# A change to a kernel

A Trainium2 kernel in Tile. Each change is traced through the code before it is run; then its result is given, and at the end why.

## The inputs

From the reference program:

~~~python
D_MODEL = 1024
BATCH = 1
SEQ = 1024
DEPTH = 1
DEC_BATCH = 1
DEC_SEQ = 512
PAST_LEN = 128
HEAD_DIM = 128
N_Q_HEADS = 8
N_KV_HEADS = 2
GROUP = N_Q_HEADS // N_KV_HEADS
Q_WIDTH = N_Q_HEADS * HEAD_DIM
KV_WIDTH = N_KV_HEADS * HEAD_DIM
WINDOW = 128
BLOCK = 128
ROT_DIM = HEAD_DIM // 4
ROPE_THETA = 500000.0
NEG_BIG = -1e30
LRU_WIDTH = 1280
LRU_BLOCKS = 10
LRU_BLOCK_DIM = LRU_WIDTH // LRU_BLOCKS
CONV_WIDTH = 4
CONV_PAD_LEFT = 2
LRU_C = 8.0
N_DIRS = 2
D_FF = ((8 * D_MODEL // 3 + 255) // 256) * 256
EPS = 1e-6
IN_WIDTH = Q_WIDTH + 2 * KV_WIDTH + 2 * LRU_WIDTH + 2 * D_MODEL
kernel_name = "hybrid_swa_rglru_parallel_encoder"
_drawn_inputs = setup_inputs
def setup_inputs(seed: int = 0) -> dict:
    key = jax.random.key(seed)
    ks = jax.random.split(key, 24)
    f32 = jnp.float32
    def nrm(k, shape, fan_in):
        return jax.random.normal(k, shape, f32) * (fan_in ** -0.5)
    def gain(k):
        return 1.0 + 0.05 * jax.random.normal(k, (DEPTH, D_MODEL), f32)
    a0 = jax.random.uniform(ks[12], (DEPTH, N_DIRS, LRU_WIDTH), f32, 0.9, 0.999)
    sig = a0 ** (1.0 / LRU_C)
    lam = jnp.log(sig) - jnp.log1p(-sig)
    return {
        "x_prompt": jax.random.normal(ks[0], (BATCH, SEQ, D_MODEL), f32),
        "x_sample": jax.random.normal(ks[1], (DEC_BATCH, DEC_SEQ, D_MODEL), f32),
        "norm_mix_pre": gain(ks[2]),
        "w_in": nrm(ks[3], (DEPTH, D_MODEL, IN_WIDTH), D_MODEL),
        "attn_sink": 0.5 * jax.random.normal(ks[4], (DEPTH, N_Q_HEADS), f32),
        "conv_w": nrm(ks[5], (DEPTH, CONV_WIDTH, LRU_WIDTH), CONV_WIDTH),
        "conv_b": 0.02 * jax.random.normal(ks[6], (DEPTH, LRU_WIDTH), f32),
        "lru_w_a": nrm(ks[7], (DEPTH, N_DIRS, LRU_BLOCKS, LRU_BLOCK_DIM, LRU_BLOCK_DIM), LRU_BLOCK_DIM),
        "lru_b_a": 0.02 * jax.random.normal(ks[8], (DEPTH, N_DIRS, LRU_WIDTH), f32),
        "lru_w_i": nrm(ks[9], (DEPTH, N_DIRS, LRU_BLOCKS, LRU_BLOCK_DIM, LRU_BLOCK_DIM), LRU_BLOCK_DIM),
        "lru_b_i": 0.02 * jax.random.normal(ks[10], (DEPTH, N_DIRS, LRU_WIDTH), f32),
        "lru_lambda": lam,
        "w_attn_proj": nrm(ks[13], (DEPTH, Q_WIDTH, D_MODEL), Q_WIDTH),
        "w_rec_proj": nrm(ks[14], (DEPTH, LRU_WIDTH, D_MODEL), LRU_WIDTH),
        "w_out": nrm(ks[15], (DEPTH, D_MODEL, D_MODEL), D_MODEL),
        "norm_mix_post": gain(ks[16]),
        "norm_ffn_pre": gain(ks[17]),
        "w_ffn_in": nrm(ks[18], (DEPTH, D_MODEL, 2 * D_FF), D_MODEL),
        "w_ffn_out": nrm(ks[19], (DEPTH, D_FF, D_MODEL), D_FF),
        "norm_ffn_post": gain(ks[20]),
    }
def setup_inputs(seed=0):
    import zlib
    import numpy as np
    out = dict(_drawn_inputs(seed))
    spreads = {}
    factors = {'attn_sink': 8.0, 'lru_b_a': 8.0, 'lru_b_i': 8.0}
    for name, (base, spread) in spreads.items():
        noise = np.random.default_rng([zlib.crc32(name.encode()), seed]).standard_normal(out[name].shape)
        drawn = base * np.exp(spread * noise) if base else spread * noise
        out[name] = __import__('jax').numpy.asarray(drawn.astype(out[name].dtype))
    for name, factor in factors.items():
        out[name] = (out[name] * factor).astype(out[name].dtype)
    return out
~~~

## The kernel

This version passes the check below.

~~~python
from contextlib import ExitStack
import numpy as np
import concourse.bass as bass
import concourse.tile as tile
from concourse import mybir
from concourse._compat import with_exitstack
F32 = mybir.dt.float32
F32R = mybir.dt.float32r
I32 = mybir.dt.int32
AF = mybir.ActivationFunctionType
ALU = mybir.AluOpType
PSUM = bass.MemoryType.PSUM
DRAM = bass.MemoryType.DRAM
D = 1024
KD = 8
T = 1536
CH = 512
SEQS = ((0, 1024), (1024, 512))
NB = 12
HD = 128
NQ = 8
NKV = 2
GRP = 4
NL = 10
FF = 2816
KF = 22
EPS = 1e-6
SCALE = 1.0 / float(np.sqrt(128.0))
NEG = -1e30
BLK_SEQ = [(0, 8)] * 8 + [(8, 12)] * 4
O_CONVW, O_CONVB, O_BA, O_BI, O_LAM = 0, 40, 50, 70, 90
O_NPRE, O_NPOST, O_NFFN, O_NFPOST, O_SINK = 110, 118, 126, 134, 142
NPAR = 150
LN2_HI = 0.693145751953125
LN2_LO = 1.42860682030941723212e-06
LOG2E = 1.4426950408889634
@with_exitstack
def layer(ctx, tc, xT, par, w_z, w_v, w_g, w_pa, w_pr, w_o, w_fi, w_fo, rope, cst, yT):
    nc = tc.nc
    pe, act, dve, pool, sp = nc.tensor, nc.scalar, nc.vector, nc.gpsimd, nc.sync
    ctx.enter_context(tc.manual_schedule())
    def f32(ap):
        return ap.bitcast(F32)
    dram = ctx.enter_context(tc.tile_pool(name="dram", bufs=1, space=DRAM))
    qsp = [dram.tile([128, T], F32, name=f"qsp{h}", tag=f"qsp{h}") for h in range(NQ)]
    ksp = [dram.tile([128, T], F32, name=f"ksp{h}", tag=f"ksp{h}") for h in range(NKV)]
    vsp = dram.tile([128, NB, 256], F32, name="vsp", tag="vsp")
    rsp = [dram.tile([128, T], F32, name=f"rsp{h}", tag=f"rsp{h}") for h in range(NL)]
    gsp = [dram.tile([128, T], F32, name=f"gsp{h}", tag=f"gsp{h}") for h in range(16)]
    asp = [dram.tile([128, T], F32, name=f"asp{h}", tag=f"asp{h}") for h in range(NQ)]
    const = ctx.enter_context(tc.tile_pool(name="const", bufs=1))
    P_ = const.tile([128, NPAR], F32, name="par")
    sp.dma_start(P_, par)
    cs = const.tile([128, 512], F32, name="cst")
    ident = cs[:, 0:128]
    mask = cs[:, 128:512]
    ones = const.tile([128, 128], F32, name="ones")
    dve.memset(ones, 1.0)
    lru = const.tile([128, 4, 20], F32, name="lru")
    negc, halfc = lru[:, 0, :], lru[:, 1, :]
    eps_t = const.tile([128, 1], F32, name="eps_t")
    dve.memset(eps_t, EPS)
    def rstd_from(ps, out, t1, n):
        act.activation(out[:, :n], ps[:, :n], AF.Abs_reciprocal_sqrt, bias=eps_t, scale=1.0 / D)
        dve.tensor_scalar(out=t1[:, n:2 * n], in0=ps[:, :n], scalar1=-0.5 / D, scalar2=-0.5 * EPS,
                          op0=ALU.mult, op1=ALU.add)
        dve.tensor_tensor(out=t1[:, :n], in0=out[:, :n], in1=out[:, :n], op=ALU.mult)
        dve.tensor_tensor(out=t1[:, :n], in0=t1[:, :n], in1=t1[:, n:2 * n], op=ALU.mult)
        dve.scalar_tensor_tensor(out=out[:, :n], in0=t1[:, :n], scalar=1.5, in1=out[:, :n],
                                 op0=ALU.add, op1=ALU.mult)
    def softplus_const(pl):
        def t(nm):
            return pl.tile([128, 20], F32, name=nm)
        ay, kf, f, e, w, w2, p, r = (t(x) for x in ("ay", "kf", "fr", "ee", "ww", "w2", "pp", "rr"))
        ki = pl.tile([128, 20], I32, name="ki")
        lam = P_[:, O_LAM:O_LAM + 20]
        dve.tensor_scalar(out=ay, in0=lam, scalar1=-1.0, scalar2=None, op0=ALU.mult)
        dve.tensor_tensor(out=ay, in0=ay, in1=lam, op=ALU.max)
        dve.tensor_scalar(out=ay, in0=ay, scalar1=87.0, scalar2=None, op0=ALU.min)
        dve.tensor_scalar(out=kf, in0=ay, scalar1=LOG2E, scalar2=None, op0=ALU.mult)
        dve.tensor_copy(ki, kf)
        dve.tensor_copy(kf, ki)
        dve.tensor_scalar(out=f, in0=kf, scalar1=LN2_HI, scalar2=None, op0=ALU.mult)
        dve.tensor_tensor(out=f, in0=f, in1=ay, op=ALU.subtract)
        dve.scalar_tensor_tensor(out=f, in0=kf, scalar=LN2_LO, in1=f, op0=ALU.mult, op1=ALU.add)
        fact = [1.0]
        for j in range(1, 12):
            fact.append(fact[-1] * j)
        dve.tensor_scalar(out=p, in0=f, scalar1=1.0 / fact[11], scalar2=1.0 / fact[10],
                          op0=ALU.mult, op1=ALU.add)
        for j in range(9, -1, -1):
            dve.tensor_tensor(out=p, in0=p, in1=f, op=ALU.mult)
            dve.tensor_scalar(out=p, in0=p, scalar1=1.0 / fact[j], scalar2=None, op0=ALU.add)
        dve.tensor_scalar(out=kf, in0=kf, scalar1=-8388608.0, scalar2=127.0 * 8388608.0,
                          op0=ALU.mult, op1=ALU.add)
        dve.tensor_copy(ki, kf)
        dve.tensor_tensor(out=e, in0=p, in1=ki.bitcast(F32), op=ALU.mult)
        dve.tensor_scalar(out=w, in0=e, scalar1=2.0, scalar2=None, op0=ALU.add)
        dve.reciprocal(w, w)
        dve.tensor_tensor(out=w, in0=w, in1=e, op=ALU.mult)
        dve.tensor_tensor(out=w2, in0=w, in1=w, op=ALU.mult)
        dve.tensor_scalar(out=p, in0=w2, scalar1=1.0 / 19.0, scalar2=1.0 / 17.0,
                          op0=ALU.mult, op1=ALU.add)
        for j in (15.0, 13.0, 11.0, 9.0, 7.0, 5.0, 3.0):
            dve.tensor_tensor(out=p, in0=p, in1=w2, op=ALU.mult)
            dve.tensor_scalar(out=p, in0=p, scalar1=1.0 / j, scalar2=None, op0=ALU.add)
        dve.tensor_tensor(out=p, in0=p, in1=w2, op=ALU.mult)
        dve.tensor_tensor(out=p, in0=p, in1=w, op=ALU.mult)
        dve.tensor_tensor(out=p, in0=p, in1=w, op=ALU.add)
        dve.tensor_scalar(out=r, in0=lam, scalar1=-1.0, scalar2=0.0, op0=ALU.mult, op1=ALU.max)
        dve.scalar_tensor_tensor(out=r, in0=p, scalar=2.0, in1=r, op0=ALU.mult, op1=ALU.add)
        dve.tensor_scalar(out=negc, in0=r, scalar1=-8.0, scalar2=None, op0=ALU.mult)
        dve.tensor_scalar(out=halfc, in0=r, scalar1=4.0, scalar2=None, op0=ALU.mult)
    wp = ctx.enter_context(tc.tile_pool(name="wp", bufs=1))
    sides = {}
    def wpair(nm):
        t = wp.tile([128, 2, 1024], F32R, name=nm, tag="w", bufs=3)
        return t[:, 0, :], t[:, 1, :]
    def split(x, hi, lo, eng):
        act.activation(hi, x, AF.Copy)
        eng.tensor_tensor(out=lo, in0=x, in1=f32(hi), op=ALU.subtract)
    class Stream:
        def __init__(self, specs):
            self.specs, self.raws, self.hls = specs, {}, {}
            self.nl = self.ns = self.i = 0
        def load_to(self, j):
            while self.nl < min(j, len(self.specs)):
                src = self.specs[self.nl][0]
                n = src.shape[1]
                r = wp.tile([128, 1024], F32, name=f"wr{self.nl}", tag="wraw", bufs=3)
                sp.dma_start(r[:, :n], src)
                self.raws[self.nl] = r[:, :n]
                self.nl += 1
        def split_to(self, j):
            while self.ns < min(j, len(self.specs)):
                self.load_to(self.ns + 1)
                _, alloc, eng = self.specs[self.ns]
                x = self.raws.pop(self.ns)
                n = x.shape[1]
                hi, lo = alloc(f"w{self.ns}")
                split(x, hi[:, :n], lo[:, :n], eng)
                self.hls[self.ns] = (hi, lo)
                self.ns += 1
        def next(self, ls=2):
            self.split_to(self.i + 1)
            w = self.hls.pop(self.i)
            self.i += 1
            self.ahead(ls)
            return w
        def ahead(self, ls=2):
            self.split_to(self.i + ls)
            self.load_to(self.ns + 3)
    def mm3(ps, ws, rhs, start=True, stop=True):
        for _ in mm3_steps(ps, ws, rhs, start, stop):
            pass
    def mm3_steps(ps, ws, rhs, start=True, stop=True):
        n = len(ws)
        for k, (wh, wl) in enumerate(ws):
            xh, xl = rhs[k]
            pe.matmul(ps, wh, xh, start=start and k == 0, stop=False)
            pe.matmul(ps, wh, xl, start=False, stop=False)
            pe.matmul(ps, wl, xh, start=False, stop=stop and k == n - 1)
            yield
    def wk(w, nk=8, m=128):
        return [(w[0][:, k * m:(k + 1) * m], w[1][:, k * m:(k + 1) * m]) for k in range(nk)]
    ZK, ZQ, ZRX, ZRG, ZGA = 0, 2, 10, 20, 30
    NHALF = 4
    cpools = {}
    def unit(nm, tag="u1"):
        return cpools[tag].tile([128, 2, CH], F32R, name=nm, tag=tag)
    def upair(nm):
        return [unit(f"{nm}{x}").rearrange("p a b -> p (a b)") for x in "hl"]
    def bpair(nm):
        t = b0.tile([128, 2, 1024], F32R, name=nm, tag="bw", bufs=1)
        return t[:, 0, :], t[:, 1, :]
    specs = [(w_v[j], wpair, pool) for j in range(2)] + [(w_z[ZK], wpair, pool), (w_z[ZK + 1], bpair, pool)]
    specs += [(w_z[ZQ + j], wpair, pool) for j in range(NQ)]
    for n in range(NL):
        specs += [(w_z[ZRX + n], wpair, pool), (w_z[ZRG + n], wpair, pool), (w_g[n], wpair, pool)]
    specs += [(w_z[ZGA + j], wpair, pool) for j in range(16)]
    for c in range(3):
        for m in range(0, KD, 4):
            specs += [(w_pa[m + i], wpair, pool) for i in range(4)]
            for i in range(4):
                specs += [(w_pr[m + i, :, 0:1024], wpair, pool), (w_pr[m + i, :, 1024:1280], wpair, pool)]
        specs += [(w_o[m], wpair if m < 3 else upair, dve) for m in range(KD)]
        for j in range(KF):
            specs += [(w_fi[j], upair if 2 <= j < NHALF else wpair, pool),
                      (w_fi[KF + j], upair if 1 <= j < NHALF else wpair, pool)]
        for m in range(KD):
            specs += [(w_fo[m, :, 0:1024], wpair, pool), (w_fo[m, :, 1024:2048], wpair, pool),
                      (w_fo[m, :, 2048:2816], wpair, pool)]
    ws = Stream(specs)
    hp_cm = tc.tile_pool(name="hp", bufs=1, side="right")
    hp = hp_cm.__enter__()
    H = [[hp.tile([128, 2, CH], F32R, name=f"h{k}_{c}") for k in range(KD)] for c in range(3)]
    def hs(c, lo=0, hi=CH):
        return [(H[c][k][:, 0, lo:hi], H[c][k][:, 1, lo:hi]) for k in range(KD)]
    b0_cm = tc.tile_pool(name="b0", bufs=2, reuse_waits="tile")
    b0 = b0_cm.__enter__()
    ps0_cm = tc.tile_pool(name="ps0", bufs=6, space=PSUM)
    ps0 = ps0_cm.__enter__()
    xs = {}
    def load_x(c, k0, k1):
        for k in range(k0, k1):
            x = b0.tile([128, CH], F32, name=f"x{c}_{k}", tag="x", bufs=10)
            sp.dma_start(x, xT[k * 128:(k + 1) * 128, c * CH:(c + 1) * CH])
            xs[c, k] = x
    for hf in range(2):
        for k in range(KD):
            if hf == 0:
                xs[0, k] = b0.tile([128, CH], F32, name=f"x0_{k}", tag="x", bufs=10)
            sp.dma_start(xs[0, k][:, hf * 256:hf * 256 + 256], xT[k * 128:(k + 1) * 128, hf * 256:hf * 256 + 256])
        if hf == 0:
            ws.load_to(2)
    ws.load_to(3)
    load_x(1, 0, 2)
    rope_t = b0.tile([32, 2, 1024], F32, name="rope_t", bufs=1)
    sp.dma_start(rope_t, rope)
    sp.dma_start(cs, cst)
    def stats_in(c, t0=0, t1=CH):
        acc = b0.tile([128, CH], F32, name=f"acc{c}_{t0}", tag="acc")[:, t0:t1]
        for k in range(KD):
            x = xs[c, k][:, t0:t1]
            if k == 0:
                act.activation(acc, x, AF.Square)
            else:
                sq = b0.tile([128, CH], F32, name=f"sq{c}_{k}", tag="sq")[:, t0:t1]
                act.activation(sq, x, AF.Square)
                dve.tensor_tensor(out=acc, in0=acc, in1=sq, op=ALU.add)
        return acc
    def rstd_in(c, acc, n=CH):
        ps = ps0.tile([128, CH], F32, name=f"pst{c}", tag="st", bufs=1)
        pe.matmul(ps[:, :n], ones, acc, start=True, stop=True)
        rstd = b0.tile([128, CH], F32, name=f"rstd{c}", tag="rstd")
        t1 = b0.tile([128, 2 * CH], F32, name=f"nt{c}", tag="nt", bufs=1)
        rstd_from(ps, rstd, t1, n)
        return rstd[:, :n]
    def norm_in(c, rstd, t0=0, t1=CH, eng=pool):
        for k in range(KD + 1):
            if k < KD:
                hf = b0.tile([128, CH], F32, name=f"hf{c}_{k}", tag="hf", bufs=3)[:, :t1 - t0]
                dve.scalar_tensor_tensor(out=hf, in0=xs[c, k][:, t0:t1], scalar=P_[:, O_NPRE + k:O_NPRE + k + 1],
                                         in1=rstd, op0=ALU.mult, op1=ALU.mult)
            if k > 0:
                hi, lo = H[c][k - 1][:, 0, t0:t1], H[c][k - 1][:, 1, t0:t1]
                split(prev, hi, lo, eng)
            prev = hf
    def rope_evac(ps, dst, t0, n=CH):
        st = b0.tile([128, CH], F32, name="qst", tag="qst", bufs=3)[:, :n]
        act.activation(st, ps[:, :n], AF.Copy)
        sw = b0.tile([32, CH], F32, name="qsw", tag="qsw", bufs=1)[:, :n]
        p0 = t0 % 1024
        dve.stream_shuffle(sw, st[0:32, :], mask=list(range(16, 32)) + list(range(16)))
        dve.tensor_tensor(out=sw, in0=sw, in1=rope_t[:, 1, p0:p0 + n], op=ALU.mult)
        dve.tensor_tensor(out=st[0:32, :], in0=st[0:32, :], in1=rope_t[:, 0, p0:p0 + n], op=ALU.mult)
        dve.tensor_tensor(out=st[0:32, :], in0=st[0:32, :], in1=sw, op=ALU.add)
        pool.dma_start(dst[:, t0:t0 + n], st)
    def v_block(b):
        ps = ps0.tile([128, 256], F32, name=f"psv{b}", tag="z")
        xr = []
        for k in range(KD):
            wt, o = wvt[k // 4], (k % 4) * 256
            xr.append((wt[0][:, o:o + 256], wt[1][:, o:o + 256]))
        mm3(ps, hs(b // 4, (b % 4) * 128, (b % 4) * 128 + 128), xr)
        st = b0.tile([128, 256], F32, name="vst", tag="vst", bufs=3)
        act.activation(st, ps, AF.Copy)
        pool.dma_start(vsp[:, b, :], st)
    def k_part(j, t0, n):
        ps = ps0.tile([128, CH], F32, name=f"psk{j}_{t0}", tag="z")
        c, o = t0 // CH, t0 % CH
        mm3(ps[:, :n], wk(wkq[j]), hs(c, o, o + n))
        rope_evac(ps, ksp[j], t0, n)
    acc = stats_in(0, 0, 256)
    rstd = rstd_in("0a", acc, 256)
    wvt = [ws.next(0) for _ in range(2)]
    norm_in(0, rstd, 0, 256, dve)
    acc = stats_in(0, 256, 512)
    v_block(0)
    v_block(1)
    rstd = rstd_in("0b", acc, 256)
    wkq = [ws.next(0) for _ in range(2)]
    norm_in(0, rstd, 256, 512, dve)
    load_x(1, 2, 8)
    acc = stats_in(1)
    for j in range(2):
        k_part(j, 0, 256)
    v_block(2)
    v_block(3)
    rstd = rstd_in(1, acc)
    norm_in(1, rstd)
    load_x(2, 0, 8)
    for j in range(2):
        k_part(j, 256, 256)
    acc = stats_in(2)
    for b in range(4, 8):
        v_block(b)
    rstd = rstd_in(2, acc)
    norm_in(2, rstd)
    for j in range(2):
        k_part(j, 512, CH)
    for b in range(8, 12):
        v_block(b)
    ws.ahead(2)
    for j in range(2):
        k_part(j, 1024, CH)
    softplus_const(b0)
    for dst in qsp:
        w = ws.next()
        for c in range(3):
            ps = ps0.tile([128, CH], F32, name=f"psq{c}", tag="z")
            mm3(ps, wk(w), hs(c))
            rope_evac(ps, dst, c * CH)
    ps0_cm.__exit__(None, None, None)
    b0_cm.__exit__(None, None, None)
    la_cm = tc.tile_pool(name="la", bufs=1, reuse_waits="tile")
    la = la_cm.__enter__()
    psA_cm = tc.tile_pool(name="psA", bufs=8, space=PSUM, reuse_waits="tile")
    psA = psA_cm.__enter__()
    rx = la.tile([128, 1541], F32, name="rx")
    pool.memset(rx[:, 0:2], 0.0)
    pool.memset(rx[:, 1026:1028], 0.0)
    pool.memset(rx[:, 1540:1541], 0.0)
    RXC = (2, 514, 1028)
    RXS = ((0, 0, 1024), (1026, 1024, 512))
    def chain_gates(n, gps, xc):
        R, I = {}, {}
        for d in range(2):
            for nm, dic, off in (("r", R, O_BA), ("i", I, O_BI)):
                dic[d] = la.tile([128, T], F32, name=f"{nm}{n}_{d}", tag=f"{nm}{d}")
                for c in range(3):
                    act.activation(dic[d][:, c * CH:(c + 1) * CH], gps[(d, nm, c)], AF.Sigmoid,
                                   bias=P_[:, off + d * NL + n:off + d * NL + n + 1])
            dve.tensor_tensor(out=I[d], in0=I[d], in1=xc, op=ALU.mult)
        return R, I
    def chain_coeffs(n, R, I):
        S = {}
        for d in range(2):
            S[d] = la.tile([128, T], F32, name=f"s{n}_{d}", tag=f"s{d}")
            act.activation(S[d], R[d], AF.Tanh, scale=halfc[:, d * NL + n:d * NL + n + 1])
        for d in range(2):
            act.activation(R[d], R[d], AF.Exp, scale=negc[:, d * NL + n:d * NL + n + 1])
        for d in range(2):
            act.activation(S[d], S[d], AF.Sqrt)
        for d in range(2):
            dve.tensor_tensor(out=I[d], in0=I[d], in1=S[d], op=ALU.mult)
            dve.scalar_tensor_tensor(out=I[d], in0=R[d], scalar=1.0, in1=I[d], op0=ALU.add, op1=ALU.mult)
        return S
    def chain_scan(n, R, I, S):
        for d in range(2):
            for s0, sl in SEQS:
                o, a, u = (x[:, s0:s0 + sl] for x in (S[d], R[d], I[d]))
                if d == 1:
                    o, a, u = o[:, ::-1], a[:, ::-1], u[:, ::-1]
                dve.tensor_tensor_scan(out=o, data0=a, data1=u, initial=0.0, op0=ALU.mult, op1=ALU.add)
    def chain_out(n, S, gel):
        pool.tensor_tensor(out=S[0], in0=S[0], in1=S[1], op=ALU.add)
        pool.tensor_tensor(out=S[0], in0=S[0], in1=gel, op=ALU.mult)
        pool.dma_start(rsp[n], S[0])
    pend = None
    for n in range(NL):
        w = ws.next()
        pss = []
        for c in range(3):
            ps = psA.tile([128, CH], F32, name=f"prx{n}_{c}", tag="z")
            mm3(ps, wk(w), hs(c))
            pss.append(ps)
        if pend:
            pend += (chain_coeffs(*pend[:3]),)
        for c in range(3):
            act.activation(rx[:, RXC[c]:RXC[c] + CH], pss[c], AF.Copy)
        xc = la.tile([128, T], F32, name=f"xc{n}", tag="xc")
        xh = la.tile([128, T], F32R, name=f"xh{n}", tag="xh")
        xl = la.tile([128, T], F32R, name=f"xl{n}", tag="xl")
        cw = [P_[:, O_CONVW + 4 * n + j:O_CONVW + 4 * n + j + 1] for j in range(4)]
        for r0, s0, sl in RXS:
            dve.tensor_scalar(out=xc[:, s0:s0 + sl], in0=rx[:, r0:r0 + sl], scalar1=cw[0],
                              scalar2=P_[:, O_CONVB + n:O_CONVB + n + 1], op0=ALU.mult, op1=ALU.add)
            for j in range(1, 4):
                dve.scalar_tensor_tensor(out=xc[:, s0:s0 + sl], in0=rx[:, r0 + j:r0 + j + sl], scalar=cw[j],
                                         in1=xc[:, s0:s0 + sl], op0=ALU.mult, op1=ALU.add)
            act.activation(xh[:, s0:s0 + sl], xc[:, s0:s0 + sl], AF.Copy)
        for r0, s0, sl in RXS:
            dve.tensor_tensor(out=xl[:, s0:s0 + sl], in0=xc[:, s0:s0 + sl], in1=f32(xh[:, s0:s0 + sl]),
                              op=ALU.subtract)
        if pend:
            chain_scan(*pend[:3], pend[4])
        w = ws.next()
        gel = la.tile([128, T], F32, name=f"gel{n}", tag="gel", bufs=2)
        for c in range(3):
            ps = psA.tile([128, CH], F32, name=f"prg{n}_{c}", tag="z")
            mm3(ps, wk(w), hs(c))
            act.activation(gel[:, c * CH:(c + 1) * CH], ps, AF.Gelu_apprx_tanh)
        w = ws.next()
        if pend:
            chain_out(n - 1, pend[4], pend[3])
        gps = {}
        for j in range(4):
            for c in range(3):
                ps = psA.tile([128, CH], F32, name=f"pg{n}_{j}_{c}", tag="z")
                mm3(ps, [(w[0][:, j * 128:(j + 1) * 128], w[1][:, j * 128:(j + 1) * 128])],
                    [(xh[:, c * CH:(c + 1) * CH], xl[:, c * CH:(c + 1) * CH])])
                gps[(j // 2, "ri"[j % 2], c)] = ps
        pend = (n, *chain_gates(n, gps, xc), gel)
    S_last = chain_coeffs(*pend[:3])
    chain_scan(*pend[:3], S_last)
    chain_out(NL - 1, S_last, pend[3])
    psA_cm.__exit__(None, None, None)
    la_cm.__exit__(None, None, None)
    b1_cm = tc.tile_pool(name="b1", bufs=2, reuse_waits="tile")
    b1 = b1_cm.__enter__()
    ps1_cm = tc.tile_pool(name="ps1", bufs=1, space=PSUM, reuse_waits="tile")
    ps1 = ps1_cm.__enter__()
    def gates():
        for j in range(16):
            w = ws.next()
            for c in range(3):
                ps = ps1.tile([128, CH], F32, name=f"pgt{j}_{c}", tag="z", bufs=3)
                for _ in mm3_steps(ps, wk(w), hs(c)):
                    yield
                st = cpools["g"].tile([128, CH], F32, name=f"gst{j}_{c}", tag="gst", bufs=2)
                act.activation(st, ps, AF.Sigmoid)
                pool.dma_start(gsp[j][:, c * CH:(c + 1) * CH], st)
    CHB = [(0, 5), (3, 8), (8, 12)]
    GROUPS = [(kv, c) for c in range(3) for kv in range(2)]
    def att_load(kv, c):
        b_lo, b_hi = CHB[c]
        nb = b_hi - b_lo
        def load(nm, src):
            r = b1.tile([128, 640], F32, name=f"{nm}{kv}{c}", tag="braw", bufs=2)
            n = src.shape[1] * (src.shape[2] if len(src.shape) > 2 else 1)
            sp.dma_start(r[:, :n] if len(src.shape) == 2 else r[:, :n].rearrange("p (b d) -> p b d", d=128), src)
            return r[:, :n]
        def qsrc(g):
            return qsp[kv * GRP + g][:, c * CH:(c + 1) * CH]
        kr = load("kr", ksp[kv][:, b_lo * 128:b_hi * 128])
        vr = load("vr", vsp[:, b_lo:b_hi, kv * 128:(kv + 1) * 128])
        yield
        kh = b1.tile([128, 2, 640], F32R, name=f"kh{kv}{c}", tag="kh", bufs=1)
        split(kr, kh[:, 0, :nb * 128], kh[:, 1, :nb * 128], dve)
        qr = [load("qr0", qsrc(0))]
        yield
        vh = b1.tile([128, 2, 640], F32R, name=f"vh{kv}{c}", tag="vh", bufs=2)
        split(vr, vh[:, 0, :nb * 128], vh[:, 1, :nb * 128], dve)
        qr.append(load("qr1", qsrc(1)))
        yield
        qs = []
        for g in range(GRP):
            qh = b1.tile([128, 2, CH], F32R, name=f"qh{kv}{c}{g}", tag="qh", bufs=6)
            split(qr[g], qh[:, 0, :], qh[:, 1, :], dve)
            qs.append(qh)
            if g < 2:
                qr.append(load(f"qr{g + 2}", qsrc(g + 2)))
            if g < GRP - 1:
                yield
        yield {"b_lo": b_lo, "k": kh, "v": vh.rearrange("p a (b d) -> p a b d", d=128), "q": qs}
    def att_scores(kv, c, b, d, out):
        s0, s1 = BLK_SEQ[b]
        w0, w1 = max(b - 1, s0), min(b + 2, s1)
        n = (w1 - w0) * 128
        mo = (w0 - (b - 1)) * 128
        sm = b1.tile([128, 4, 4], F32, name=f"sm{kv}{b}", tag="sm", bufs=4)
        Ps = []
        for g in range(GRP):
            ps = ps1.tile([128, 384], F32, name=f"pss{kv}{b}{g}", tag="s", bufs=2)
            qo = (b - 4 * c) * 128
            ko = (w0 - d["b_lo"]) * 128
            qh, kh = d["q"][g], d["k"]
            mm3(ps[:, :n], [(qh[:, 0, qo:qo + 128], qh[:, 1, qo:qo + 128])],
                [(kh[:, 0, ko:ko + n], kh[:, 1, ko:ko + n])])
            p = b1.tile([128, 384], F32, name=f"p{kv}{b}{g}", tag="p", bufs=5)
            dve.tensor_tensor_reduce(out=p[:, :n], in0=ps[:, :n], in1=mask[:, mo:mo + n], scale=SCALE,
                                     scalar=P_[:, O_SINK + kv * GRP + g:O_SINK + kv * GRP + g + 1],
                                     op0=ALU.add, op1=ALU.max, accum_out=sm[:, 0, g:g + 1])
            dve.tensor_scalar(out=sm[:, 0, g:g + 1], in0=sm[:, 0, g:g + 1], scalar1=-1.0, scalar2=None, op0=ALU.mult)
            act.activation(p[:, :n], p[:, :n], AF.Exp, bias=sm[:, 0, g:g + 1], accum_out=sm[:, 1, g:g + 1])
            Ps.append(p)
            yield
        dve.tensor_tensor(out=sm[:, 2, :], in0=P_[:, O_SINK + kv * GRP:O_SINK + (kv + 1) * GRP], in1=sm[:, 0, :],
                          op=ALU.add)
        act.activation(sm[:, 2, :], sm[:, 2, :], AF.Exp)
        dve.tensor_tensor(out=sm[:, 3, :], in0=sm[:, 1, :], in1=sm[:, 2, :], op=ALU.add)
        dve.reciprocal(sm[:, 3, :], sm[:, 3, :])
        for g in range(GRP):
            dve.tensor_scalar(out=Ps[g][:, :n], in0=Ps[g][:, :n], scalar1=sm[:, 3, g:g + 1], scalar2=None, op0=ALU.mult)
        out.append((kv, c, b, w0, w1, Ps, d))
    def att_trans(kv, c, b, w0, w1, Ps, d, out):
        pts = []
        for j in range(w1 - w0):
            pt = ps1.tile([128, 512], F32, name=f"pt{kv}{b}{j}", tag="t", bufs=2)
            for g in range(GRP):
                pe.transpose(pt[:, g * 128:(g + 1) * 128], Ps[g][:, j * 128:(j + 1) * 128], ident)
            p2 = b1.tile([128, 2, 512], F32R, name=f"p2{kv}{b}{j}", tag="p2", bufs=3)
            act.activation(p2[:, 0, :], pt, AF.Copy)
            dve.tensor_tensor(out=p2[:, 1, :], in0=pt, in1=f32(p2[:, 0, :]), op=ALU.subtract)
            pts.append(p2)
            yield
        out.append((kv, c, b, w0, w1, pts, d))
    def att_pv(kv, c, b, w0, w1, pts, d):
        ps = ps1.tile([128, 512], F32, name=f"po{kv}{b}", tag="o", bufs=1)
        vh = d["v"]
        o = w0 - d["b_lo"]
        for _ in mm3_steps(ps, [(vh[:, 0, o + j, :], vh[:, 1, o + j, :]) for j in range(w1 - w0)],
                           [(p[:, 0, :], p[:, 1, :]) for p in pts]):
            yield
        st = b1.tile([128, GRP, 128], F32, name=f"ast{kv}{b}", tag="ast", bufs=2)
        act.activation(st, ps.rearrange("p (g q) -> p g q", q=128), AF.Copy)
        for g in range(GRP):
            pool.dma_start(asp[kv * GRP + g][:, b * 128:(b + 1) * 128], st[:, g, :])
    def attention():
        d = None
        ld = att_load(*GROUPS[0])
        for _ in range(7):
            d = next(ld)
            yield
        s1 = None
        for i, (kv, c) in enumerate(GROUPS):
            for b in range(4 * c, 4 * c + 4):
                o1, o2 = [], []
                if s1 is not None:
                    for _ in att_trans(*s1, o2):
                        if b == 4 * c:
                            d = next(ld, None) or d
                        yield
                if b == 4 * c:
                    for x in ld:
                        d = x or d
                yield from att_scores(kv, c, b, d, o1)
                s1 = o1[0]
                if o2:
                    for _ in att_pv(*o2[0]):
                        if b == 4 * c + 3 and i + 1 < len(GROUPS):
                            next(ld)
                        yield
                if b == 4 * c + 1 and i + 1 < len(GROUPS):
                    ld = att_load(*GROUPS[i + 1])
                    next(ld)
        o2 = []
        yield from att_trans(*s1, o2)
        yield from att_pv(*o2[0])
    def split_unit(x, u):
        split(x, u[:, 0, :], u[:, 1, :], dve)
        return u[:, 0, :], u[:, 1, :]
    ga, at = gates(), attention()
    A_STEPS = 7 + 6 * 16 + 68 + 68 + 1
    Z0, Z_STEPS = 40, 13 * 24
    cpools["g"] = b1
    for i in range(Z0):
        next(ga)
    ia = 0
    for i in range(Z_STEPS - Z0):
        next(ga)
        while ia * (Z_STEPS - Z0) < (i + 1) * A_STEPS and ia < A_STEPS:
            next(at, None)
            ia += 1
    for _ in at:
        pass
    b1_cm.__exit__(None, None, None)
    pre_cm = tc.tile_pool(name="pre", bufs=1, reuse_waits="tile")
    pre = pre_cm.__enter__()
    def ar_src(c, k):
        return (asp[k] if k < 8 else rsp[k - 8])[:, c * CH:(c + 1) * CH]
    AR, raws = [], []
    cpools["g"] = pre
    for i in range(3 * 24):
        next(ga, None)
        if i % 4 == 0 and i < 64:
            r = pre.tile([128, CH], F32, name=f"arr{i}", tag="arr", bufs=2)
            sp.dma_start(r, ar_src(0, i // 4))
            raws.append(r)
        if i % 4 == 3 and len(AR) < 16:
            k = len(AR)
            AR.append(split_unit(raws[k], pre.tile([128, 2, CH], F32R, name=f"ar0_{k}")))
    for _ in ga:
        pass
    ps1_cm.__exit__(None, None, None)
    hp_cm.__exit__(None, None, None)
    cp = ctx.enter_context(tc.tile_pool(name="cp", bufs=1, side="right", reuse_waits="tile"))
    u2p = ctx.enter_context(tc.tile_pool(name="u2", bufs=10, side="right", reuse_waits="tile"))
    psC = ctx.enter_context(tc.tile_pool(name="psC", bufs=7, space=PSUM, reuse_waits="tile"))
    cpools["u2"] = u2p
    def t2(nm, tag, bufs):
        return cp.tile([128, CH], F32, name=nm, tag=tag, bufs=bufs)
    def th(nm, tag, bufs):
        return cp.tile([128, 256], F32, name=nm, tag=tag, bufs=bufs)
    def halves(u, hf):
        return u[0][:, hf * 256:(hf + 1) * 256], u[1][:, hf * 256:(hf + 1) * 256]
    class Norm:
        def __init__(self, nm, n):
            self.nm, self.n, self.k = nm, n, 0
            self.acc = [th(f"acc{nm}{i}", "acc", 2) for i in range(n // 256)]
        def add(self, src, eng):
            for i, a in enumerate(self.acc):
                x = src[:, i * 256:(i + 1) * 256]
                if self.k == 0:
                    act.activation(a, x, AF.Square)
                else:
                    sq = th(f"sq{self.nm}", "sq", 3)
                    act.activation(sq, x, AF.Square)
                    eng.tensor_tensor(out=a, in0=a, in1=sq, op=ALU.add)
            self.k += 1
        def rstd(self):
            rs = []
            for i, a in enumerate(self.acc):
                ps = psC.tile([128, CH], F32, name=f"st{self.nm}", tag="st", bufs=1)
                pe.matmul(ps[:, :256], ones, a, start=True, stop=True)
                r = th(f"r{self.nm}", "rst", 2)
                rstd_from(ps, r, t2(f"t{self.nm}", "gat", 4), 256)
                rs.append(r)
            return rs
    def both_norms(c, hf, mix, X, H2, n1):
        sl = slice(hf * 256, (hf + 1) * 256)
        r, = n1.rstd()
        yield
        n2 = Norm(f"b{c}{hf}", 256)
        for m in range(KD):
            dve.scalar_tensor_tensor(out=mix[m][:, sl], in0=mix[m][:, sl], scalar=P_[:, O_NPOST + m:O_NPOST + m + 1],
                                     in1=r, op0=ALU.mult, op1=ALU.mult)
            dve.tensor_tensor(out=X[m][:, sl], in0=X[m][:, sl], in1=mix[m][:, sl], op=ALU.add)
            n2.add(X[m][:, sl], dve)
            if m % 2 == 1:
                yield
        r, = n2.rstd()
        yield
        prev = None
        for m in range(KD + 1):
            if m < KD:
                h = th(f"hf{c}{hf}{m}", "sq", 3)
                dve.scalar_tensor_tensor(out=h, in0=X[m][:, sl], scalar=P_[:, O_NFFN + m:O_NFFN + m + 1], in1=r,
                                         op0=ALU.mult, op1=ALU.mult)
            if m > 0:
                split(prev, H2[m - 1][:, 0, sl], H2[m - 1][:, 1, sl], dve)
            prev = h
            if m % 2 == 0 and m:
                yield
    def last_norm(c, fo, X, n3):
        rs = n3.rstd()
        yield
        for m in range(KD):
            for i in range(2):
                f = fo[m][:, i * 256:(i + 1) * 256]
                dve.scalar_tensor_tensor(out=f, in0=f, scalar=P_[:, O_NFPOST + m:O_NFPOST + m + 1], in1=rs[i],
                                         op0=ALU.mult, op1=ALU.mult)
            pool.tensor_tensor(out=fo[m], in0=fo[m], in1=X[m], op=ALU.add)
            sp.dma_start(yT[m * 128:(m + 1) * 128, c * CH:(c + 1) * CH], fo[m])
            yield
    def ar_load(c, ahead):
        while len(raws) < min(len(AR) + ahead, 18):
            r = t2(f"arr{c}_{len(raws)}", "gat", 4)
            sp.dma_start(r, ar_src(c, len(raws)))
            raws.append(r)
    fin = iter(())
    for c in range(3):
        c0, c1 = c * CH, (c + 1) * CH
        def ar_next():
            ar_load(c, 1)
            k = len(AR)
            AR.append(split_unit(raws[k], unit(f"ar{c}_{k}", "u1" if c else "u2")))
            ar_load(c, 2)
        M = []
        for m in range(0, KD, 4):
            pas = []
            for i in range(4):
                w = ws.next()
                ps = psC.tile([128, CH], F32, name=f"pa{c}_{m + i}", tag="z")
                mm3(ps, wk(w), AR[:8])
                pas.append(ps)
                if m == 0:
                    for _ in range(4):
                        if len(AR) < 18:
                            ar_next()
                next(fin, None)
                next(fin, None)
            for i in range(4):
                g1, g2 = t2(f"ga{c}_{m + i}", "gat", 4), t2(f"gr{c}_{m + i}", "gat", 4)
                sp.dma_start(g1, gsp[m + i][:, c0:c1])
                sp.dma_start(g2, gsp[8 + m + i][:, c0:c1])
                w1 = ws.next()
                ps = psC.tile([128, CH], F32, name=f"pr{c}_{m + i}", tag="z")
                mm3(ps, wk(w1), AR[8:16], stop=False)
                w2 = ws.next()
                mm3(ps, wk(w2, 2), AR[16:18], start=False)
                dve.tensor_tensor(out=g1, in0=g1, in1=pas[i], op=ALU.mult)
                dve.tensor_tensor(out=g2, in0=g2, in1=ps, op=ALU.mult)
                dve.tensor_tensor(out=g2, in0=g2, in1=g1, op=ALU.add)
                u = unit(f"M{c}_{m + i}", "u2")
                act.activation(u[:, 0, :], g2, AF.Copy)
                dve.tensor_tensor(out=u[:, 1, :], in0=g2, in1=f32(u[:, 0, :]), op=ALU.subtract)
                M.append((u[:, 0, :], u[:, 1, :]))
                next(fin, None)
        for _ in fin:
            pass
        if c == 0:
            pre_cm.__exit__(None, None, None)
            cpools["u1"] = ctx.enter_context(tc.tile_pool(name="u1", bufs=20, reuse_waits="tile"))
        AR, raws = [], []
        X = []
        for m in range(KD):
            x = t2(f"xr{c}_{m}", "x2", 8)
            sp.dma_start(x, xT[m * 128:(m + 1) * 128, c0:c1])
            X.append(x)
        mix = [t2(f"mx{c}_{m}", "mx", 8) for m in range(KD)]
        H2 = None
        wo = []
        gen = iter(())
        STEPS = (1, 1, 2, 1, 1, 1, 1, 2)
        for hf in range(2):
            n1 = Norm(f"a{c}{hf}", 256)
            for m in range(KD):
                if hf == 0:
                    wo.append(ws.next(min(2, KD - 1 - m)))
                ps = psC.tile([128, CH], F32, name=f"pw{c}_{hf}{m}", tag="z")
                mm3(ps[:, :256], wk(wo[m]), [halves(u, hf) for u in M])
                act.activation(mix[m][:, hf * 256:(hf + 1) * 256], ps[:, :256], AF.Copy)
                n1.add(ps[:, :256], dve)
                for _ in range(STEPS[m]):
                    next(gen, None)
                if hf and m in (3, 5, 7):
                    ws.ahead((m - 1) // 2)
            for _ in gen:
                pass
            if hf == 0:
                H2 = [unit(f"H2{c}_{m}") for m in range(KD)]
            gen = both_norms(c, hf, mix, X, H2, n1)
        Fr = []
        def glu(j, hf, pg, pu, u):
            sl = slice(0, CH) if hf is None else slice(hf * 256, (hf + 1) * 256)
            n = CH if hf is None else 256
            s = t2(f"sl{c}_{j}", "gat", 4)[:, :n]
            act.activation(s, pg[:, :n], AF.Silu)
            dve.tensor_tensor(out=s, in0=s, in1=pu[:, :n], op=ALU.mult)
            act.activation(u[:, 0, sl], s, AF.Copy)
            dve.tensor_tensor(out=u[:, 1, sl], in0=s, in1=f32(u[:, 0, sl]), op=ALU.subtract)
        H2r = [(u[:, 0, :], u[:, 1, :]) for u in H2]
        wf = []
        for hf in range(2):
            late = []
            for j in range(NHALF):
                if hf == 0:
                    Fr.append(unit(f"F{c}_{j}", "u2"))
                    wf.append([])
                pgu = []
                for i in range(2):
                    if hf == 0:
                        wf[j].append(ws.next(min(3, 2 * (NHALF - j) - 1 - i)))
                    ps = psC.tile([128, CH], F32, name=f"fh{c}_{j}{i}", tag="z")
                    mm3(ps[:, :256], wk(wf[j][i]), [halves(u, hf) for u in H2r])
                    pgu.append(ps)
                    for _ in range(STEPS[2 * j + i] if hf == 0 else 0):
                        next(gen, None)
                late.append((j, hf, *pgu, Fr[j]))
                if hf or j >= 2:
                    for x in late:
                        glu(*x)
                    late = []
                if hf:
                    ws.ahead(2)
            for _ in gen:
                pass
        for j in range(NHALF, KF):
            pgu = []
            for i in range(2):
                w = ws.next()
                ps = psC.tile([128, CH], F32, name=f"ff{c}_{j}{i}", tag="z")
                mm3(ps, wk(w), H2r)
                pgu.append(ps)
            Fr.append(unit(f"F{c}_{j}", "u2" if j < 10 else "u1"))
            glu(j, None, *pgu, Fr[j])
        Fs = [(u[:, 0, :], u[:, 1, :]) for u in Fr]
        n3 = Norm(f"c{c}", CH)
        fo = [t2(f"fo{c}_{m}", "mx", 8) for m in range(KD)]
        for m in range(KD):
            ps = psC.tile([128, CH], F32, name=f"pf{c}_{m}", tag="z")
            for i in range(3):
                w = ws.next()
                mm3(ps, wk(w, (8, 8, 6)[i]), Fs[8 * i:8 * i + 8], start=i == 0, stop=i == 2)
            act.activation(fo[m], ps, AF.Copy)
            n3.add(ps, pool if m < KD - 1 else dve)
            if c < 2:
                ar_load(c + 1, 2)
                k = len(AR)
                AR.append(split_unit(raws[k], unit(f"ar{c + 1}_{k}")))
        fin = last_norm(c, fo, X, n3)
    for _ in fin:
        pass
def _wtiles(w, mt=128):
    k, m = w.shape
    return np.ascontiguousarray(
        w.reshape(k // 128, 128, m // mt, mt).transpose(2, 1, 0, 3)).reshape(m // mt, 128, (k // 128) * mt)
def _cols(v):
    return np.ascontiguousarray(v.reshape(-1, 128).T)
def kernel(**inputs):
    import concourse.bacc as bacc
    from concourse.bass_utils import run_bass_kernel_spmd
    a = {k: np.asarray(v) for k, v in inputs.items()}
    x = np.concatenate([a["x_prompt"][0], a["x_sample"][0]], axis=0)
    xT = np.ascontiguousarray(x.T)
    w_in = a["w_in"][0]
    wt = _wtiles(w_in)
    order = list(range(8, 10)) + list(range(0, 8)) + list(range(12, 48))
    w_z = np.ascontiguousarray(wt[order])
    w_v = np.ascontiguousarray(
        w_in[:, 1280:1536].reshape(2, 4, 128, 256).transpose(0, 2, 1, 3)).reshape(2, 128, 1024)
    ga = np.stack([a["lru_w_a"][0], a["lru_w_i"][0]], axis=1)
    w_g = np.ascontiguousarray(ga.transpose(2, 3, 0, 1, 4)).reshape(10, 128, 512)
    sink = np.broadcast_to(a["attn_sink"][0][None, :], (128, 8))
    conv_w = a["conv_w"][0].reshape(4, 10, 128).transpose(2, 1, 0).reshape(128, 40)
    par = np.ascontiguousarray(np.concatenate([
        conv_w, _cols(a["conv_b"][0]), _cols(a["lru_b_a"][0]), _cols(a["lru_b_i"][0]), _cols(a["lru_lambda"][0]),
        _cols(a["norm_mix_pre"][0]), _cols(a["norm_mix_post"][0]), _cols(a["norm_ffn_pre"][0]),
        _cols(a["norm_ffn_post"][0]), sink], axis=1))
    half = 16
    inv = np.power(500000.0, -(np.arange(half, dtype=np.float32) / np.float32(half)).astype(np.float64)).astype(np.float32)
    pos = np.arange(1024).astype(np.float32)
    ang = (inv[:, None] * pos[None, :]).astype(np.float64)
    co, si = np.cos(ang).astype(np.float32), np.sin(ang).astype(np.float32)
    rope = np.ascontiguousarray(np.stack([np.concatenate([co, co]), np.concatenate([-si, si])], axis=1))
    q = np.arange(128)[:, None]
    k = np.arange(384)[None, :] - 128
    mask = np.where(np.abs(k - q) <= 128, np.float32(0), np.float32(NEG)).astype(np.float32)
    cst = np.ascontiguousarray(np.concatenate(
        [np.eye(128, dtype=np.float32), mask], axis=1))
    arrays = {
        "xT": xT, "par": par, "w_z": w_z, "w_v": w_v, "w_g": w_g,
        "w_pa": _wtiles(a["w_attn_proj"][0]), "w_pr": _wtiles(a["w_rec_proj"][0]),
        "w_o": _wtiles(a["w_out"][0]), "w_fi": _wtiles(a["w_ffn_in"][0]), "w_fo": _wtiles(a["w_ffn_out"][0]),
        "rope": rope, "cst": cst,
    }
    nc = bacc.Bacc("TRN2", target_bir_lowering=False, num_devices=1)
    args = [nc.dram_tensor(n, v.shape, mybir.dt.from_np(v.dtype), kind="ExternalInput").ap() for n, v in arrays.items()]
    args.append(nc.dram_tensor("yT", (D, T), F32, kind="ExternalOutput").ap())
    with tile.TileContext(nc) as tc:
        layer(tc, *args)
    r = run_bass_kernel_spmd(nc, [arrays], core_ids=[0])
    y = np.ascontiguousarray(r.results[0]["yT"].T)
    return (np.ascontiguousarray(y[:1024]).reshape(1, 1024, 1024), np.ascontiguousarray(y[1024:]).reshape(1, 512, 1024))
~~~

## The check

Each version is built for the chip and then run in the instruction-level simulator with its race detector on. The run must end, and the outputs must be finite and agree with the reference within bounds. A version can fail by a data race, a semaphore race, a deadlock, NaN or inf, wrong values, a read of memory that it has not written, or a refusal by the build. The simulator fills memory that was never written with NaN and refuses most reads of bytes that still belong to an earlier tile. Tile gives a tile its slot at its first write; tiles of one tag take their slots in the order in which the code first writes them, while other ready work may be reordered; a deadlock over slots is found when the kernel is built. The race detector takes semaphore waits and drains, with what follows from them, as order. Queue order serves between TensorE's matmuls and transposes, except in the row-tile case below; on another engine it does not order a compute instruction's write after an earlier compute instruction's read, whatever the distance. It also counts as data races, when nothing orders them, two engines on one PSUM bank and 32-partition quadrant, reads included; two matmuls from different row tiles of one tiling mode into one bank and quadrant; and two Pool instructions in which different Q7 cores both read or both write the same 16 partitions, the cores being counted from each operand's start partition. A wait on an engine's compute instruction covers its earlier compute instructions. Most reads of SBUF or PSUM bytes last written under another tensor's name are refused, padding included.

## Change 1, to the kernel above

~~~diff
--- before.py
+++ after.py
@@ -60,14 +60,14 @@
     negc, halfc = lru[:, 0, :], lru[:, 1, :]
     eps_t = const.tile([128, 1], F32, name="eps_t")
     dve.memset(eps_t, EPS)
+    def rstd_from2(ps, out, t1, t2):
+        act.activation(out, ps, AF.Abs_reciprocal_sqrt, bias=eps_t, scale=1.0 / D)
+        dve.tensor_scalar(out=t2, in0=ps, scalar1=-0.5 / D, scalar2=-0.5 * EPS, op0=ALU.mult, op1=ALU.add)
+        dve.tensor_tensor(out=t1, in0=out, in1=out, op=ALU.mult)
+        dve.tensor_tensor(out=t1, in0=t1, in1=t2, op=ALU.mult)
+        dve.scalar_tensor_tensor(out=out, in0=t1, scalar=1.5, in1=out, op0=ALU.add, op1=ALU.mult)
     def rstd_from(ps, out, t1, n):
-        act.activation(out[:, :n], ps[:, :n], AF.Abs_reciprocal_sqrt, bias=eps_t, scale=1.0 / D)
-        dve.tensor_scalar(out=t1[:, n:2 * n], in0=ps[:, :n], scalar1=-0.5 / D, scalar2=-0.5 * EPS,
-                          op0=ALU.mult, op1=ALU.add)
-        dve.tensor_tensor(out=t1[:, :n], in0=out[:, :n], in1=out[:, :n], op=ALU.mult)
-        dve.tensor_tensor(out=t1[:, :n], in0=t1[:, :n], in1=t1[:, n:2 * n], op=ALU.mult)
-        dve.scalar_tensor_tensor(out=out[:, :n], in0=t1[:, :n], scalar=1.5, in1=out[:, :n],
-                                 op0=ALU.add, op1=ALU.mult)
+        rstd_from2(ps[:, :n], out[:, :n], t1[:, :n], t1[:, n:2 * n])
     def softplus_const(pl):
         def t(nm):
             return pl.tile([128, 20], F32, name=nm)
@@ -589,38 +589,50 @@
         def __init__(self, nm, n):
             self.nm, self.n, self.k = nm, n, 0
             self.acc = [th(f"acc{nm}{i}", "acc", 2) for i in range(n // 256)]
+        def square(self, src):
+            self.sq = []
+            for i, a in enumerate(self.acc):
+                sq = a if self.k == 0 else th(f"sq{self.nm}", "sq", 3)
+                act.activation(sq, src[:, i * 256:(i + 1) * 256], AF.Square)
+                self.sq.append(sq)
+            self.k += 1
+        def accumulate(self, eng=dve):
+            for a, sq in zip(self.acc, self.sq):
+                if sq is not a:
+                    eng.tensor_tensor(out=a, in0=a, in1=sq, op=ALU.add)
         def add(self, src, eng):
+            self.square(src)
+            self.accumulate(eng)
+        def rstd(self):
+            n = 256 * len(self.acc)
+            ps = psC.tile([128, CH], F32, name=f"st{self.nm}", tag="st", bufs=1)
             for i, a in enumerate(self.acc):
-                x = src[:, i * 256:(i + 1) * 256]
-                if self.k == 0:
-                    act.activation(a, x, AF.Square)
-                else:
-                    sq = th(f"sq{self.nm}", "sq", 3)
-                    act.activation(sq, x, AF.Square)
-                    eng.tensor_tensor(out=a, in0=a, in1=sq, op=ALU.add)
-            self.k += 1
-        def rstd(self):
-            rs = []
-            for i, a in enumerate(self.acc):
-                ps = psC.tile([128, CH], F32, name=f"st{self.nm}", tag="st", bufs=1)
-                pe.matmul(ps[:, :256], ones, a, start=True, stop=True)
-                r = th(f"r{self.nm}", "rst", 2)
-                rstd_from(ps, r, t2(f"t{self.nm}", "gat", 4), 256)
-                rs.append(r)
-            return rs
+                pe.matmul(ps[:, i * 256:(i + 1) * 256], ones, a, start=True, stop=True)
+            r = (th if n == 256 else t2)(f"r{self.nm}", "rst" if n == 256 else "gat", 2 if n == 256 else 4)
+            t1 = t2(f"t{self.nm}", "gat", 4)
+            if n == 256:
+                rstd_from(ps, r, t1, n)
+            else:
+                t3 = t2(f"u{self.nm}", "gat", 4)
+                rstd_from2(ps, r, t1, t3)
+            return r
     def both_norms(c, hf, mix, X, H2, n1):
         sl = slice(hf * 256, (hf + 1) * 256)
-        r, = n1.rstd()
+        r = n1.rstd()
         yield
         n2 = Norm(f"b{c}{hf}", 256)
-        for m in range(KD):
-            dve.scalar_tensor_tensor(out=mix[m][:, sl], in0=mix[m][:, sl], scalar=P_[:, O_NPOST + m:O_NPOST + m + 1],
-                                     in1=r, op0=ALU.mult, op1=ALU.mult)
-            dve.tensor_tensor(out=X[m][:, sl], in0=X[m][:, sl], in1=mix[m][:, sl], op=ALU.add)
-            n2.add(X[m][:, sl], dve)
+        for m in range(KD + 2):
+            if m < KD:
+                dve.tensor_tensor(out=mix[m][:, sl], in0=mix[m][:, sl], in1=r, op=ALU.mult)
+            if 0 < m <= KD:
+                dve.tensor_tensor(out=X[m - 1][:, sl], in0=X[m - 1][:, sl], in1=mix[m - 1][:, sl], op=ALU.add)
+            if m > 1:
+                n2.accumulate()
+            if 0 < m <= KD:
+                n2.square(X[m - 1][:, sl])
             if m % 2 == 1:
                 yield
-        r, = n2.rstd()
+        r = n2.rstd()
         yield
         prev = None
         for m in range(KD + 1):
@@ -634,13 +646,10 @@
             if m % 2 == 0 and m:
                 yield
     def last_norm(c, fo, X, n3):
-        rs = n3.rstd()
+        r = n3.rstd()
         yield
         for m in range(KD):
-            for i in range(2):
-                f = fo[m][:, i * 256:(i + 1) * 256]
-                dve.scalar_tensor_tensor(out=f, in0=f, scalar=P_[:, O_NFPOST + m:O_NFPOST + m + 1], in1=rs[i],
-                                         op0=ALU.mult, op1=ALU.mult)
+            dve.tensor_tensor(out=fo[m], in0=fo[m], in1=r, op=ALU.mult)
             pool.tensor_tensor(out=fo[m], in0=fo[m], in1=X[m], op=ALU.add)
             sp.dma_start(yT[m * 128:(m + 1) * 128, c * CH:(c + 1) * CH], fo[m])
             yield
@@ -703,7 +712,7 @@
         H2 = None
         wo = []
         gen = iter(())
-        STEPS = (1, 1, 2, 1, 1, 1, 1, 2)
+        STEPS = (1, 1, 2, 1, 1, 1, 2, 2)
         for hf in range(2):
             n1 = Norm(f"a{c}{hf}", 256)
             for m in range(KD):
@@ -711,7 +720,8 @@
                     wo.append(ws.next(min(2, KD - 1 - m)))
                 ps = psC.tile([128, CH], F32, name=f"pw{c}_{hf}{m}", tag="z")
                 mm3(ps[:, :256], wk(wo[m]), [halves(u, hf) for u in M])
-                act.activation(mix[m][:, hf * 256:(hf + 1) * 256], ps[:, :256], AF.Copy)
+                act.activation(mix[m][:, hf * 256:(hf + 1) * 256], ps[:, :256], AF.Copy,
+                               scale=P_[:, O_NPOST + m:O_NPOST + m + 1])
                 n1.add(ps[:, :256], dve)
                 for _ in range(STEPS[m]):
                     next(gen, None)
@@ -739,15 +749,22 @@
                 if hf == 0:
                     Fr.append(unit(f"F{c}_{j}", "u2"))
                     wf.append([])
-                pgu = []
-                for i in range(2):
-                    if hf == 0:
+                if hf == 0:
+                    for i in range(2):
                         wf[j].append(ws.next(min(3, 2 * (NHALF - j) - 1 - i)))
-                    ps = psC.tile([128, CH], F32, name=f"fh{c}_{j}{i}", tag="z")
-                    mm3(ps[:, :256], wk(wf[j][i]), [halves(u, hf) for u in H2r])
-                    pgu.append(ps)
-                    for _ in range(STEPS[2 * j + i] if hf == 0 else 0):
+                pgu = [psC.tile([128, CH], F32, name=f"fh{c}_{j}{i}", tag="z") for i in range(2)]
+                gens = [mm3_steps(pgu[i][:, :256], wk(wf[j][i]), [halves(u, hf) for u in H2r]) for i in range(2)]
+                if j == 0:
+                    for _ in zip(*gens, strict=True):
+                        pass
+                    for _ in range(STEPS[0] + STEPS[1] if hf == 0 else 0):
                         next(gen, None)
+                else:
+                    for i in range(2):
+                        for _ in gens[i]:
+                            pass
+                        for _ in range(STEPS[2 * j + i] if hf == 0 else 0):
+                            next(gen, None)
                 late.append((j, hf, *pgu, Fr[j]))
                 if hf or j >= 2:
                     for x in late:
@@ -774,7 +791,7 @@
             for i in range(3):
                 w = ws.next()
                 mm3(ps, wk(w, (8, 8, 6)[i]), Fs[8 * i:8 * i + 8], start=i == 0, stop=i == 2)
-            act.activation(fo[m], ps, AF.Copy)
+            act.activation(fo[m], ps, AF.Copy, scale=P_[:, O_NFPOST + m:O_NFPOST + m + 1])
             n3.add(ps, pool if m < KD - 1 else dve)
             if c < 2:
                 ar_load(c + 1, 2)
~~~

### Trace

1. Hunks in order.
- `rstd_from2` is split out, and `rstd_from` calls it with the same slices.
- `Norm` gains `square` and `accumulate` (tags `acc` 2 slots, `sq` 3). `rstd` puts both halves in one `st` PSUM tile. For n=512 it takes `r`, `t1`, `t3` from tag `gat` (4 slots) instead of `rst`.
- `both_norms` is software-pipelined over `range(KD + 2)`, and the `O_NPOST` scalar leaves it.
- `last_norm` makes one multiply by a 512-wide `r`.
- `STEPS[6]` goes from 1 to 2.
- The `mix` copy gains `scale=O_NPOST`.
- In the GLU half loop both weights are fetched first, two `z` tiles are declared together, and j=0 is interleaved.
- The `fo` copy gains `scale=O_NFPOST`.

2. Arithmetic. The old form was (mix·gain)·r. The new one applies the gain in the copy and r later. `n1.add(ps[:, :256], dve)` and `n3.add(ps, ...)` still square the raw PSUM, so the statistics carry no gain. The new operand is a [128,1] pointer scale on `AF.Copy`. The Trainium skill, "ScalarE: Activation LUTs", says an ACTIVATE takes scale and bias as immediates or per-partition pointers. The table page adds that Copy gets special operand handling, without saying what it refuses. The builder's check is not printed. Both columns of `P_` are written by the first DMA.

3. `rstd` with n=512. Two matmuls with `start=True` write columns 0:256 and 256:512 of one bank. The Trainium skill, "PSUM — Partial Sum Buffer", says the first flag clears bits and not data, so columns 0:256 survive. Nothing accumulates onto them afterwards, and all 512 columns are written before ScalarE reads. In `rstd_from2` the first writes go `r` (ScalarE), `t3` (VectorE), `t1`, each over the full width before it is read. The three tiles fit four slots when the tag is otherwise free.

4. `both_norms` loop. At m=0 it scales mix0. At m=1 it scales mix1, adds X0 += mix0, and squares X0 into `acc` (k=0). At m=2 `accumulate` skips because `sq is a`, then X1 is squared into an `sq` tile. At m=3 X1² is added. At m=8 X7 is added, X6² accumulated and X7 squared. At m=9 X7² is accumulated. All eight terms enter once.

5. `sq` slots. An n2 square now stays live across a yield. Meanwhile `n1.add` takes one `sq` tile at a time and frees it with its own add. The peak is two of three, and the `h` tiles come after the last accumulate. No shortage arises.

6. Yields. There is 1 after the first `rstd`, 5 in the loop (m=1,3,5,7,9), 1 after the second `rstd`, and 4 at the end (m=2,4,6,8), making 11. `STEPS` sums to 1+1+2+1+1+1+2+2 = 11, which matches. The hf=1 generator finishes inside the hf=0 GLU pass, before hf=1 reads those halves of H2.

7. `acc` and `rst` slots. For hf=1, n1's `acc` is written at m=0 before the generator's first step reads the earlier n1 `acc`. That makes two live, and the earlier is freed by a matmul that does not need the later. n2's `acc` is first written at step 2 and takes the freed slot.

8. GLU loop. At j=0 the calls `ws.next(3)` twice split through index 4 of the group. The `wpair` entries are gate0, up0 and gate1, which fill the 3 `w` slots, and the rest are `upair`. At j=3, i=1 the argument is min(3, 1) = 1, so `split_to(self.i + 1)` splits one spec beyond the group. That is `w_fi[4]`, a `wpair`, and the old code made the same call. Recount: after the last pop `self.i` is 8 and `ahead(1)` splits up to 9, so index 8 is split during hf=0 while the `w` slots are held until hf=1. The expression is 2·(4−3)−1−1 = 0, not 1, so nothing beyond the group is split, and the suspicion falls. `zip` drains both generators over 8 steps into separate banks, each with its own start flag. PSUM stays at 7 `z` banks plus 1 `st`. In hf=0 the pairs j=0,1,2 hold 6 banks until `glu` at j=2.

9. The lifetime of `r` in `last_norm`. It now holds a `gat` slot until the multiply at m=7. `fin` is stepped during the next chunk's first `m=0` block. Each of the four `pa` trips makes 2 steps, so step 1 is `rstd` and steps 2 to 8 are m=0 to 6. The m=7 multiply is issued only by `next(fin, None)` at the end of the first `pr` trip (m=0, i=0).

10. `gat` state at c=1 entry. The `fo` loop splits raws 0 to 7, and `ar_load(c + 1, 2)` at m=7 leaves raw 8 loaded and unsplit. Trip i=0 runs four `ar_next` calls, splitting 8 to 11 and leaving raws 12 and 13 live. `rstd` then needs `r`, `t3` and `t1`, which with two raws makes five tiles for four slots. Before, it needed one `t` tile at a time beside two raws, three in all.

11. Does that shortage clear by itself? Four slots hold raw12, raw13, `r` and `t3`, and the write of `t1` needs a fifth.
- `t1` is written by `dve.tensor_tensor(out=t1, in0=out, in1=out)`.
- `r` is freed only at m=7. `t3` is freed by the instruction after the write of `t1`.
- raw12 is freed by its split, an ScalarE copy and a VectorE subtract, written in trip i=1 after the `t1` write.
- The kernel runs under `tc.manual_schedule()`. If VectorE keeps code order, the subtract stands behind the blocked `t1` write and the cycle is closed.
- If other ready work may be reordered, the split of raw12 could pass, since it needs only a `u1` slot. At that point `u1` (20 slots) holds ar0 to ar11, the F units being freed after the `fo` matmuls.

12. Under strict rotation of four slots the allocation order is raw12, raw13, `r`, then `t3` and `t1`. `t1` lands on raw12's slot, with the same wait. Raw15 or raw16 would later land on `r`'s slot and wait for m=7, with the PE needing that unit for `pr`. The hand-placed steps of this kernel point to code order on each engine, and there the cycle of step 11 stands.

13. Remaining `gat` use. In the `pr` trip i=0, `r`, g1 and g2 make three, and the raws are all split by trip i=2. For c=2 the final `fin` runs with no raws, so three slots suffice.

14. Weighing. The arithmetic, yields, PSUM banks and `sq` slots close. The pointer scale on Copy is a small risk of refusal. The five-in-four demand on `gat` at c=1 is shown by the printed lines, and under manual scheduling it blocks VectorE ahead of the subtract that would free the slot. The forecast is a slot deadlock found at build, with a pass possible only if the split is reordered.

Verdict before the run: it deadlocks (chance of passing: 22 in 100).

### Result

The version deadlocked.

~~~text
DeadlockException: Deadlock detected!
Tile tc0_12169 (needed by I-12173, InstTensorTensor from kernel.py::66) is waiting for a slot of tag 'gat' of pool 'cp' (bufs=4); all of that tag's slots are held by arr1_12_12158, arr1_13_12163, rc0_12168, uc0_12170.
If the tiles on a line above must be live at the same time, raise bufs= for their tag or give some of them another tag.
  line 849, in kernel: with tile.TileContext(nc) as tc:
~~~

## Trying a fix

Step 10 found it: the four `gat` slots are held by `arr1_12`, `arr1_13`, `rc0` and `uc0`, while `tc0` (`t1`) needs a fifth. The 512-wide `rstd` can manage with `r` and one temporary; folding epsilon into a scalar on `ps` removes `t3` and keeps full width.

~~~diff
--- before.py
+++ after.py
@@ -614,6 +614,9 @@
                 rstd_from(ps, r, t1, n)
             else:
-                t3 = t2(f"u{self.nm}", "gat", 4)
-                rstd_from2(ps, r, t1, t3)
+                act.activation(r, ps, AF.Abs_reciprocal_sqrt, bias=eps_t, scale=1.0 / D)
+                dve.tensor_tensor(out=t1, in0=r, in1=r, op=ALU.mult)
+                dve.scalar_tensor_tensor(out=t1, in0=ps, scalar=D * EPS, in1=t1, op0=ALU.add, op1=ALU.mult)
+                dve.tensor_scalar(out=t1, in0=t1, scalar1=-0.5 / D, scalar2=1.5, op0=ALU.mult, op1=ALU.add)
+                dve.tensor_tensor(out=r, in0=t1, in1=r, op=ALU.mult)
             return r
     def both_norms(c, hf, mix, X, H2, n1):
~~~

Two raws, `r` and `t1` make exactly four. `t1` is free before raw 14 is loaded, and afterwards two raws plus `r`, or `g1`, `g2` plus `r`, make three. No space is added. The formula is the same correction, r·(1.5 − 0.5·(ps + D·EPS)/D·r²), with only rounding moved, and one PSUM input per instruction. The remaining risk is a fault later in the run that the deadlock hid, such as the pointer scale on Copy. Chance of passing: 86 in 100.

The patched version passed the check.

The forecast held: the build finds an order for `gat`, and the run ends with values within bounds, though the patched version was not run on a chip. This cures the fault, since the wide `rstd` needs one slot fewer, and adds no wait on another tile. It gives up the separate factor in `t3`, so that product now follows r², and the wide call of `rstd_from2`. The passing run showed no other place to mend.

## Why change 1 failed

The rule comes from the message: tiles of one tag that must be live together have to fit its `bufs`. A tile whose last reader has to wait for the blocked write cannot give its slot back.

Before the change `r` lay in `rst` and `rstd` used one `gat` scratch tile for each 256-wide half, so that two loaded raws left room. That `tc.manual_schedule()` keeps the subtract behind the blocked write is likely; the message does not state it.

On a chip. The build stops while the instructions are being ordered, so no program exists and nothing reaches a chip.

The trace in hindsight. The verdict before the run was right, and steps 10 and 11 decided it: the first counted the demand on `gat`, the second picked the blocked write of `t1`.

Steps 11 and 12 had to guess what `tc.manual_schedule()` does; the deadlock shows that the split of raw 12 did not pass. The patched version keeps the pointer `scale` on `AF.Copy`, which settles step 2's doubt about a refusal by the build.

To carry over. When a change moves a tile into a shared tag or adds scratch tiles to it inside a generator that is stepped later, count the tag's live tiles at the point where the generator is resumed, prefetched loads included, against `bufs`. Check too whether the instruction that frees a slot has to wait for the blocked write, through the order of its engine or through its data.
